# A change to a kernel

A Trainium2 kernel in raw Bass. Each change is traced through the code before it is run; then its result is given, and at the end why.

## The inputs

From the reference program:

~~~python
D_MODEL = 2048
BATCH = 1
SEQ = 256
DEPTH = 2
MEM_LEN = 256
HEAD_DIM = 128
N_MIX_HEADS = 12
N_MEM_HEADS = 4
MIX_WIDTH = N_MIX_HEADS * HEAD_DIM
MEM_WIDTH = N_MEM_HEADS * HEAD_DIM
CAT_WIDTH = MIX_WIDTH + MEM_WIDTH
Q_LORA = 512
KV_LORA = 512
QK_NOPE = 128
QK_ROPE = 64
V_HEAD = HEAD_DIM
ROPE_THETA = 10000.0
Q_BLOCK = 128
MLA_MIX_IN = Q_LORA + KV_LORA + QK_ROPE
MLA_IN = MLA_MIX_IN + MEM_WIDTH
CONV_WIDTH = 4
CHUNK = 64
GDN_MIX_IN = 4 * MIX_WIDTH + 2 * N_MIX_HEADS
GDN_IN = GDN_MIX_IN + MEM_WIDTH
D_FF = 4 * D_MODEL
ALPHA = (2 * DEPTH) ** 0.25
BETA_INIT = (8 * DEPTH) ** -0.25
N_MLA = (DEPTH + 1) // 2
N_GDN = DEPTH // 2
LN_EPS = 1e-5
RMS_EPS = 1e-6
kernel_name = "hybrid_mla_gdn_deepnorm_memory"
_drawn_inputs = setup_inputs
def setup_inputs(seed: int = 0) -> dict:
    key = jax.random.key(seed)
    ks = jax.random.split(key, 24)
    f32 = jnp.float32
    nrm = lambda k, shape, scale: jax.random.normal(k, shape, f32) * scale
    gain = lambda k, shape: 1.0 + 0.02 * jax.random.normal(k, shape, f32)
    offset = jax.random.randint(ks[2], (BATCH, 1), 0, 1024, dtype=jnp.int32)
    positions = (offset + jnp.arange(SEQ, dtype=jnp.int32)[None, :]).astype(jnp.int32)
    dt = jnp.exp(jax.random.uniform(ks[11], (N_GDN, N_MIX_HEADS), f32, np.log(1e-3), np.log(1e-1)))
    return {
        "x": jax.random.normal(ks[0], (BATCH, SEQ, D_MODEL), f32),
        "mem": jax.random.normal(ks[1], (BATCH, MEM_LEN, D_MODEL), f32),
        "positions": positions,
        "mla_w_in": nrm(ks[3], (N_MLA, D_MODEL, MLA_IN), D_MODEL ** -0.5),
        "mla_q_norm": gain(ks[4], (N_MLA, Q_LORA)),
        "mla_w_uq": nrm(ks[5], (N_MLA, Q_LORA, N_MIX_HEADS * (QK_NOPE + QK_ROPE)), Q_LORA ** -0.5),
        "mla_kv_norm": gain(ks[6], (N_MLA, KV_LORA)),
        "mla_w_ukv": nrm(ks[7], (N_MLA, KV_LORA, N_MIX_HEADS * (QK_NOPE + V_HEAD)), KV_LORA ** -0.5),
        "gdn_w_in": nrm(ks[8], (N_GDN, D_MODEL, GDN_IN), D_MODEL ** -0.5),
        "gdn_conv": nrm(ks[9], (N_GDN, CONV_WIDTH, 3 * MIX_WIDTH), CONV_WIDTH ** -0.5),
        "gdn_a_log": jnp.log(jax.random.uniform(ks[10], (N_GDN, N_MIX_HEADS), f32, 1.0, 16.0)),
        "gdn_dt_bias": dt + jnp.log(-jnp.expm1(-dt)),
        "gdn_o_norm": gain(ks[12], (N_GDN, HEAD_DIM)),
        "mem_w_kv": nrm(ks[13], (DEPTH, D_MODEL, 2 * MEM_WIDTH), D_MODEL ** -0.5),
        "w_out": nrm(ks[14], (DEPTH, CAT_WIDTH, D_MODEL), CAT_WIDTH ** -0.5 * BETA_INIT),
        "ln1_g": gain(ks[15], (DEPTH, D_MODEL)),
        "ln1_b": nrm(ks[16], (DEPTH, D_MODEL), 0.02),
        "mlp_w1": nrm(ks[17], (DEPTH, D_MODEL, D_FF), D_MODEL ** -0.5),
        "mlp_w2": nrm(ks[18], (DEPTH, D_FF, D_MODEL), D_FF ** -0.5 * BETA_INIT),
        "ln2_g": gain(ks[19], (DEPTH, D_MODEL)),
        "ln2_b": nrm(ks[20], (DEPTH, D_MODEL), 0.02),
    }
def setup_inputs(seed=0):
    import zlib
    import numpy as np
    out = dict(_drawn_inputs(seed))
    spreads = {}
    factors = {'mla_q_norm': 8.0,
     'mla_kv_norm': 8.0,
     'gdn_o_norm': 29.021,
     'mem': 3.629,
     'mem_w_kv': 3.543}
    for name, (base, spread) in spreads.items():
        noise = np.random.default_rng([zlib.crc32(name.encode()), seed]).standard_normal(out[name].shape)
        drawn = base * np.exp(spread * noise) if base else spread * noise
        out[name] = __import__('jax').numpy.asarray(drawn.astype(out[name].dtype))
    for name, factor in factors.items():
        out[name] = (out[name] * factor).astype(out[name].dtype)
    return out
~~~

## The kernel

This version passes the check below. Parts that the changes do not touch are left out, as marked.

~~~python
from contextlib import ExitStack
import numpy as np
import concourse.bass as bass
from concourse import mybir
F32 = mybir.dt.float32
F32R = mybir.dt.float32r
BF16 = mybir.dt.bfloat16
I32 = mybir.dt.int32
ACT = mybir.ActivationFunctionType
ALU = mybir.AluOpType
AX = mybir.AxisListType
P = 128
D = 2048
S = 256
TT = S // P
KT = D // P
NH = 12
NM = 4
MIXW = NH * P
LORA = 512
ROPE = 64
HR = ROPE // 2
QKD = P + ROPE
# ... lines 24 to 31 left out
NRAW = 4
NSPLIT = 4
CK = 2
CN = 512
PANEL = KT // CK
GROUPS = FF // D
UP = D // CN
# ... lines 39 to 49 left out
STAGES = [
    ("memk0", 1, PANEL), ("memv0", 1, PANEL), ("cq", 1, PANEL), ("ckv", 1, PANEL), ("kr", 1, 1),
    ("qm0", 1, PANEL), ("qrope", 2, 2), ("qnope", 3, 2), ("knope", 3, 2), ("v", 3, 2),
    ("out0", UP, PANEL), ("mlp0", 2 * UP * GROUPS, PANEL),
# ... lines 54 to 57 left out
TURNS = [("mem0", 8), ("x", 8), ("cq", 2), ("ckv", 2), ("ln1_0", 8), ("mem1", 8), ("ln2_0", 8),
         *[(f"gdn{g}", 2) for g in range(HG)], ("ln1_1", 8)]
def positions(stages):
    at, n = {}, 0
    for name, k in stages:
        at[name] = n
        n += k
    return at, n
# ... lines 66 to 75 stand in the diff
    pass
def place(nc):
    b = Buffers()
    base = 16640
    end = 229344
# ... lines 81 to 85 left out
    b.raw, o = at("raw", [P, NRAW, CK, CN], F32, base)
    b.whi, o = at("whi", [P, NSPLIT, CK, CN], F32R, o)
    b.wlo, o = at("wlo", [P, NSPLIT, CK, CN], F32R, o)
    x_region = o
    b.xs, o = at("xs", [P, 2, KT, S], F32R, o)
    b.xh, b.xl = b.xs[:, 0], b.xs[:, 1]
    h_region = o
    b.hh, o = at("hh", [P, KT, S], F32R, o)
    b.hl, o = at("hl", [P, KT, S], F32R, o)
# ... lines 95 to 97 left out
    b.causal, o = at("causal", [P, TT, S], BF16, o)
# ... lines 99 to 135 left out
    b.kb, o = at("kb", quad, F32, o)
    b.kt, o = at("kt", quad, F32, o)
# ... lines 138 to 153 left out
    b.ch, o = at("ch", [P, 8, S], F32R, stage)
    b.cl, o = at("cl", [P, 8, S], F32R, o)
    b.qn, o = at("qn", [P, NH, S], F32, o)
    b.kn, o = at("kn", [P, NH, S], F32, o)
# ... lines 158 to 174 left out
    b.vrows, r = at("vrows", [P, TT, MIXW], F32, x_region)
    b.qrrow, r = at("qrrow", [P, TT, NH, ROPE], F32, r)
# ... lines 177 to 192 left out
        self.lo_ready = signal("lo_ready")
        self.chunk_used = signal("chunk_used")
        self.panel_free = signal("panel_free")
# ... lines 196 to 210 left out
        self.turn_f = signal("turn_f")
# ... lines 212 to 235 left out
        self.rot_done = signal("rot_done")
        self.rot_t = signal("rot_t")
        self.rot_out = signal("rot_out")
# ... lines 239 to 309 left out
        self.pt_out = signal("pt_out")
        self.o_done = signal("o_done")
        self.o_hi = signal("o_hi")
        self.o_lo = signal("o_lo")
        self.mem_part = [self.mem_part0, self.mem_part1, self.mem_part2, self.mem_part3]
        self.raw_ready = [self.raw_ready0, self.raw_ready1, self.raw_ready2, self.raw_ready3]
def build(nc, x, mem, positions_, mla_w_in, mla_q_norm, mla_w_uq, mla_kv_norm, mla_w_ukv, gdn_w_in, gdn_conv,
          gdn_a_log, gdn_dt_bias, gdn_o_norm, mem_w_kv, w_out, ln1_g, ln1_b, mlp_w1, mlp_w2, ln2_g, ln2_b, out):
    with ExitStack() as ctx:
        b = place(nc)
        sem = Semaphores(lambda name: ctx.enter_context(nc.semaphore(name)))
        quad_ps = [ctx.enter_context(nc.psum_tensor(f"quad{i}", [P, 4, 512], F32)) for i in range(2)]
        panel_ps = [quad_ps[i][:, 0:2, :] for i in range(2)]
        turn_ps = [quad_ps[0][:, 2 + i, :] for i in range(2)]
        pt_ps, o_ps = quad_ps[1][:, 2, :], quad_ps[1][:, 3, :]
        block = ctx.enter_context(nc.Block())
        scale_mla = float(QKD) ** -0.5
# ... lines 327 to 333 left out
        def _(sp):
            def load(c, src, off=0):
                slot = c % NRAW
                if c >= NRAW:
                    sp.wait_ge(sem.lo_ready, off + (c - NRAW + 1))
                inc = 32 // len(src)
                for dst, s in src:
                    sp.dma_start(dst(slot), s).then_inc(sem.raw_ready[slot], inc)
            def whole(w, kt, cols):
                return [(lambda slot: b.raw[:, slot],
                         w[kt * P:(kt + CK) * P, cols].rearrange("(t p) n -> p t n", p=P))]
# ... lines 345 to 370 left out
            def mlp(l, name):
                c0 = CHUNK_AT[name]
                with sp.Fori(0, GROUPS) as g:
                    for u in range(UP):
                        for ci in range(PANEL):
                            load(c0 + u * PANEL + ci,
                                 [(lambda slot: b.raw[:, slot],
                                   mlp_w1[l, ci * CK * P:(ci + 1) * CK * P, bass.ds(g * D + u * CN, CN)]
                                   .rearrange("(t p) n -> p t n", p=P))], g * GCH)
                    for u in range(UP):
                        for ci in range(PANEL):
                            load(c0 + (UP + u) * PANEL + ci,
                                 [(lambda slot: b.raw[:, slot],
                                   mlp_w2[l, bass.ds(g * D + ci * CK * P, CK * P), u * CN:(u + 1) * CN]
                                   .rearrange("(t p) n -> p t n", p=P))], g * GCH)
            for ci in range(PANEL):
                load(CHUNK_AT["memk0"] + ci, whole(mem_w_kv[0], ci * CK, slice(0, CN)))
                if ci == NRAW - 1:
                    small_inputs()
            panel(CHUNK_AT["memv0"], mem_w_kv[0], CN)
            panel(CHUNK_AT["cq"], mla_w_in[0], 0)
            panel(CHUNK_AT["ckv"], mla_w_in[0], LORA)
            load(CHUNK_AT["kr"], [(lambda slot: b.raw[:, slot].rearrange("p t (k c) -> p (t k) c", c=ROPE),
                                   mla_w_in[0, :, 2 * LORA:2 * LORA + ROPE].rearrange("(t p) n -> p t n", p=P))])
            panel(CHUNK_AT["qm0"], mla_w_in[0], 2 * LORA + ROPE)
            for name, w, width, nh, lo, hi in (("qrope", mla_w_uq, QKD, 6, P, QKD), ("qnope", mla_w_uq, QKD, 4, 0, P),
                                               ("knope", mla_w_ukv, 2 * P, 4, 0, P), ("v", mla_w_ukv, 2 * P, 4, P, 2 * P)):
# ... lines 398 to 406 stand in the diff
                    gain_rows(ln1_g[0:1, :], ln1_b[0:1, :])
                    sp.dma_start(b.mrow[:, :, :], mem[0].rearrange("(t p) n -> p t n", p=P)).then_inc(sem.mem_in, 16)
                panel(out_chunk("out0", u, 0), w_out[0], u * CN)
            mlp(0, "mlp0")
            sp.wait_ge(sem.z_ready, 1)
            gain_rows(ln2_g[0:1, :], ln2_b[0:1, :])
            panel(CHUNK_AT["memk1"], mem_w_kv[1], 0)
            panel(CHUNK_AT["memv1"], mem_w_kv[1], CN)
            load(CHUNK_AT["ab"], [(lambda slot: b.raw[:, slot].rearrange("p t (k c) -> p (t k) c", c=ROPE),
                                   gdn_w_in[0, :, GDN_AB:GDN_AB + ROPE].rearrange("(t p) n -> p t n", p=P))])
            for g in range(HG):
                for i, n in enumerate("qkvz"):
                    panel(CHUNK_AT[f"{n}{g}"], gdn_w_in[0], i * MIXW + g * CN)
            panel(CHUNK_AT["qm1"], gdn_w_in[0], GDN_QM)
            for u in range(UP):
                if u == 2:
                    sp.wait_ge(sem.o_lo, NH + 2 * NM)
                    gain_rows(ln1_g[1:2, :], ln1_b[1:2, :])
                panel(CHUNK_AT["out1"] + u * PANEL, w_out[1], u * CN)
# ... lines 426 to 428 left out
            for j in range(4):
                for t in range(TT):
                    sp.wait_ge(sem.fin, 2 * j + t + 1)
                    c = slice(j * CN, (j + 1) * CN)
# ... lines 433 to 435 left out
        def _(pe):
            def panel_t(p, c0, chunks, ah, al, ready, off=0, poff=0, part=None):
                ps = panel_ps[p % 2]
                first, after = part or (0, chunks)
                if p >= 2 and first == 0:
                    pe.wait_ge(sem.panel_free, poff + (p - 1))
                for ci in range(first, after):
                    c = c0 + ci
                    slot = c % NSPLIT
                    pe.wait_ge(sem.lo_ready, off + (c + 1))
                    ready(ci)
                    for j in range(4):
                        o = ps[:, j // 2, (j % 2) * S:(j % 2 + 1) * S]
                        cols = slice(j * P, (j + 1) * P)
                        for k in range(CK):
                            kt = ci * CK + k
                            start = ci == 0 and k == 0 and j % 2 == 0
                            stop = ci == chunks - 1 and k == CK - 1
                            nc.tensor.matmul(o, b.whi[:, slot, k, cols], ah[:, kt, :], start=start, stop=False,
                                             skip_group_check=True)
                            nc.tensor.matmul(o, b.whi[:, slot, k, cols], al[:, kt, :], start=False, stop=False,
                                             skip_group_check=True)
                            last = nc.tensor.matmul(o, b.wlo[:, slot, k, cols], ah[:, kt, :], start=False,
                                                    stop=stop, skip_group_check=True)
                    last.then_inc(sem.chunk_used, 1)
            def panel_up(p, c0, ready, off=0, poff=0, part=None):
                ps = quad_ps[p % 2]
                first, after = part or (0, PANEL)
                if first == 0:
                    pe.wait_ge(sem.panel_free, poff + (p - 1))
                for ci in range(first, after):
                    c = c0 + ci
                    slot = c % NSPLIT
                    pe.wait_ge(sem.lo_ready, off + (c + 1))
# ... lines 470 to 484 left out
                    last.then_inc(sem.chunk_used, 1)
            def panel_r(p, c0, chunks, ah, al, ready, n=CN, ck=CK, off=0, poff=0, part=None, ends_rows=False,
                        at=None):
                ps = panel_ps[p % 2]
                first, after = part or (0, chunks)
                if p >= 2 and first == 0:
                    pe.wait_ge(sem.panel_free, poff + (p - 1))
                for ci in range(first, after):
                    c = at(ci) if at else c0 + ci
                    slot = c % NSPLIT
                    pe.wait_ge(sem.lo_ready, off + (c + 1))
                    ready(ci)
                    hi = b.whi[:, slot].rearrange("p t (k c) -> p (t k) c", c=CN * CK // ck)
                    lo = b.wlo[:, slot].rearrange("p t (k c) -> p (t k) c", c=CN * CK // ck)
                    for t in range(TT):
                        for k in range(ck):
                            kt = ci * ck + k
                            toks = slice(t * P, (t + 1) * P)
                            start = ci == 0 and k == 0
                            stop = ci == chunks - 1 and k == ck - 1
                            nc.tensor.matmul(ps[:, t, 0:n], ah[:, kt, toks], hi[:, k, 0:n], start=start, stop=False)
                            nc.tensor.matmul(ps[:, t, 0:n], ah[:, kt, toks], lo[:, k, 0:n], start=False, stop=False)
                            last = nc.tensor.matmul(ps[:, t, 0:n], al[:, kt, toks], hi[:, k, 0:n], start=False,
                                                    stop=stop)
                        if ends_rows and ci == chunks - 1 and t == 0:
                            last.then_inc(sem.half_rows, 1)
                    last.then_inc(sem.chunk_used, 1)
            def panel_short(p, c, ready):
                slot = c % NSPLIT
                pe.wait_ge(sem.panel_free, p - 1)
                pe.wait_ge(sem.lo_ready, c + 1)
# ... lines 516 to 524 left out
                last.then_inc(sem.chunk_used, 1)
# ... lines 526 to 533 left out
            def turn(g, src, kts, bank=None):
                ps = turn_ps[g % 2] if bank is None else bank
                if g >= 2:
                    pe.wait_ge(sem.turn_f, g - 1)
# ... lines 538 to 543 left out
            def after_turn(name, per=CK):
                return lambda ci: pe.wait_ge(sem.turn_lo, TURN_AT[name] + (ci + 1) * per // 2)
# ... lines 546 to 556 left out
            for k in range(2 * PANEL):
                if k < 2 * PANEL - 1:
                    first_turn(k + 1)
                if k < PANEL:
                    panel_t(PANEL_AT["memk0"], CHUNK_AT["memk0"], PANEL, b.hh, b.hl, after_turn("mem0"), part=(k, k + 1))
                else:
                    panel_r(PANEL_AT["memv0"], CHUNK_AT["memv0"], PANEL, b.hh, b.hl, after_turn("mem0"),
                            part=(k - PANEL, k - PANEL + 1))
            pe.wait_ge(sem.vec_in, 16 * 9)
            for i, rows in enumerate((P, 9 + CB, 3 * CB)):
                last = nc.tensor.transpose(pt_ps[:, i * P:i * P + rows], b.vrow[0:rows, i, :], b.ident[0:rows, 0:rows])
            last.then_inc(sem.vec_t, 1)
            panel_r(PANEL_AT["cq"], CHUNK_AT["cq"], PANEL, b.xh, b.xl, after_turn("x"))
            panel_r(PANEL_AT["ckv"], CHUNK_AT["ckv"], PANEL, b.xh, b.xl, after_turn("x"))
            pe.wait_ge(sem.c_norm, 1)
            for k in range(2):
                turn(TURN_AT["cq"] + k, b.cqrow, 2 * k)
            panel_short(PANEL_AT["kr"], CHUNK_AT["kr"], after_turn("x", KT))
            panel_t(PANEL_AT["qm0"], CHUNK_AT["qm0"], PANEL, b.xh, b.xl, after_turn("x"), part=(0, 1))
            pe.wait_ge(sem.vcol_set, 1)
            pe.wait_ge(sem.panel_free, PANEL_AT["kr"] + 1)
            short_rows(b.kcol, sem.kr_t)
            panel_t(PANEL_AT["qm0"], CHUNK_AT["qm0"], PANEL, b.xh, b.xl, after_turn("x"), part=(1, PANEL))
            pe.wait_ge(sem.c_norm, 2)
            for k in range(2):
                turn(TURN_AT["ckv"] + k, b.ckvrow, 2 * k)
            pe.wait_ge(sem.rot_done, 1)
            for t in range(TT):
# ... lines 585 to 603 stand in the diff
                        last = nc.tensor.transpose(
                            pt_ps[:, (i * TT + t) * P:(i * TT + t + 1) * P],
                            b.qrrow[:, t, 2 * pair:2 * pair + 2, :].rearrange("p a c -> p (a c)"), b.ident[:, :])
                last.then_inc(sem.rot_t, 1)
            def scores(n, causal, q, k, rope):
# ... lines 609 to 611 left out
                if causal:
                    nc.tensor.matmul(ps[:, :], b.identb[:, :], b.causal[:, :, :].rearrange("p t s -> p (t s)"),
                                     start=True, stop=False, skip_group_check=True)
                for t in range(TT):
                    toks = slice(t * P, (t + 1) * P)
                    nk = P * (t + 1) if causal else S
                    last = nc.tensor.matmul(ps[:, t * S:t * S + nk], q[:, toks], k[:, 0:nk], start=not causal and t == 0,
                                            stop=not rope, skip_group_check=True)
                    if rope:
                        half, pair = rope
                        last = nc.tensor.matmul(ps[:, t * S:t * S + nk], b.qrt[:, pair, toks], b.krt[:, half, 0:nk],
# ... lines 623 to 629 stand in the diff
                    pe.wait_ge(sem.pt_out, n)
                for i, (kb, t) in enumerate(key_blocks(n)):
                    last = nc.tensor.transpose(pt_ps[:, i * P:(i + 1) * P],
                                               b.prob[:, n % 2, t, kb * P:(kb + 1) * P], b.ident[:, :])
                last.then_inc(sem.pt_done, 1)
            def values(n, v):
                pe.wait_ge(sem.pt_out, n + 1)
                if n >= 1:
                    pe.wait_ge(sem.o_lo, n)
                blocks = key_blocks(n)
                for kb in range(TT):
                    tiles = [t for k, t in blocks if k == kb]
                    i = blocks.index((kb, tiles[0])) * P
# ... lines 643 to 665 stand in the diff
                panel_r(PANEL_AT["out1"], CHUNK_AT["out1"], PANEL, b.hh, b.hl,
                        lambda ci: pe.wait_ge(sem.o_lo, NH + NM + max(0, 2 * ci + 2 - NH)), part=(ci, ci + 1))
            def out1_step(i):
                if i < NH // CK:
                    out1_chunk(i)
                if i == 1:
                    pe.wait_ge(sem.a_o, HG * NC)
                if i == 2:
# ... lines 674 to 684 stand in the diff
            def norm_turns(name, n, first, after):
                for k in range(first, after):
                    if k < 2:
                        pe.wait_ge(sem.ln_first, 2 * n + k + 1)
                    else:
                        pe.wait_ge(sem.ln_n, 2 * 3 * n + 2 * (k // 2))
                    turn(TURN_AT[name] + k, b.z, 2 * k)
            def mlp(l, name, turned, n, after_chunk=None):
                p0, c0 = PANEL_AT[name], CHUNK_AT[name]
                for k in range(PANEL // 2):
                    norm_turns(turned, n, 2 * k, 2 * k + 2)
                    panel_up(p0, c0, after_turn(turned), part=(k, k + 1))
                mlp_group(l, name, turned, 0, PANEL // 2)
                with pe.Fori(1, GROUPS - (after_chunk is not None)) as g:
                    mlp_group(l, name, turned, g)
                if after_chunk is not None:
                    mlp_group(l, name, turned, GROUPS - 1, after_chunk=after_chunk)
            def mlp_group(l, name, turned, g, done=0, after_chunk=None):
                p0, c0 = PANEL_AT[name], CHUNK_AT[name]
                off, poff = g * GCH, g * 2 * UP
                for u in range(UP):
                    panel_up(p0 + u, c0 + u * PANEL, after_turn(turned), off, poff,
                             part=(done if u == 0 else 0, PANEL))
                for u in range(UP):
                    parts = [(0, PANEL)] if after_chunk is None or u < UP - 1 else [(i, i + 1) for i in range(PANEL)]
                    for part in parts:
                        panel_r(p0 + UP + u, c0 + (UP + u) * PANEL, PANEL, b.hh, b.hl,
                                lambda ci: pe.wait_ge(sem.hid_lo, g * UP + (GROUPS * UP * l + ci * CK // UP + 1)),
# ... lines 713 to 745 left out
            def beside(g, i0, n=1):
                for i in range(i0, i0 + n):
                    if i < PANEL:
                        panel_r(PANEL_AT[f"z{g}"], CHUNK_AT[f"z{g}"], PANEL, b.xh, b.xl, after_turn("ln2_0"),
                                part=(i, i + 1))
# ... lines 751 to 753 left out
            def gdn(g):
# ... lines 755 to 757 left out
                for t in tiles:
                    pe.wait_ge(sem.kn_set, g + 1)
                    if g:
                        pe.wait_ge(sem.turn_f, TURN_AT[f"gdn{g}"])
# ... lines 762 to 764 left out
                for t in tiles:
# ... lines 766 to 768 left out
                    each(lambda h, o, s_: nc.tensor.transpose(o, b.kb[:, t, h, :], b.ident[:, :]), side_ps[t], sem.p_kbt)
# ... lines 770 to 868 left out
            pe.wait_ge(sem.panel_free, PANEL_AT["ab"] + 1)
# ... lines 870 to 873 left out
            pe.wait_ge(sem.turn_f, TURN_AT["gdn0"])
# ... lines 875 to 892 left out
            pe.wait_ge(sem.turn_lo, TURN_AT[f"gdn{HG - 1}"])
            pe.wait_ge(sem.panel_free, PANEL_AT["out1"])
# ... lines 895 to 901 left out
        def _(act):
            def split(c, off=0):
                slot = c % NRAW
                uses = chunk_uses(slot, c)
                act.wait_ge(sem.raw_ready[slot], off * (32 // NRAW) + 32 * uses)
                if c >= NSPLIT:
                    act.wait_ge(sem.chunk_used, off + (c - NSPLIT + 1))
                nc.scalar.activation(b.whi[:, c % NSPLIT], b.raw[:, slot], ACT.Copy).then_inc(sem.hi_ready, 1)
            fed = [0]
            def feed(k):
                for _ in range(k):
                    if fed[0] < CHUNKS:
                        split(fed[0])
                        fed[0] += 1
            def panel_end(name, i=0, off=0):
                chunks = {n: c for n, _, c in STAGES}[name]
                c = CHUNK_AT[name] + (i + 1) * chunks
                act.wait_ge(sem.chunk_used, off + c)
            def banks(name, i=0):
                return panel_ps[(PANEL_AT[name] + i) % 2]
            def split_turn(g, dst, kt):
                act.wait_ge(sem.turn_f, g + 1)
                nc.scalar.activation(dst[:, kt:kt + 2, :].rearrange("p k s -> p (k s)"), b.xf[:, g % 2, :],
                                     ACT.Copy).then_inc(sem.turn_hi, 1)
            def take_t(name, i, dst, h0, scale):
                panel_end(name, i)
                for j in range(2):
                    last = nc.scalar.activation(dst[:, h0 + 2 * j:h0 + 2 * j + 2, :].rearrange("p k s -> p (k s)"),
                                                banks(name, i)[:, j, :], ACT.Copy, scale=scale)
                last.then_inc(sem.panel_free, 1)
# ... lines 932 to 956 left out
            last.then_inc(sem.panel_free, 1)
# ... lines 958 to 961 left out
            for name, dst in (("cq", b.cqrow), ("ckv", b.ckvrow)):
                if name == "ckv":
                    feed(PANEL)
                panel_end(name)
                for t in range(TT):
                    last = nc.scalar.activation(dst[:, t, :], banks(name)[:, t, :], ACT.Copy)
                last.then_inc(sem.panel_free, 1)
            for k in range(2):
                split_turn(TURN_AT["cq"] + k, b.ch, 2 * k)
            feed(1)
            panel_end("kr")
            nc.scalar.activation(b.kcol[:, :, :].rearrange("p a s -> p (a s)"), banks("kr")[:, 0, :], ACT.Copy).then_inc(sem.panel_free, 1)
            act.wait_ge(sem.kr_t, 1)
            nc.scalar.activation(b.krow[:, :, :, :].rearrange("p t a c -> p (t a c)"), pt_ps[:, 0:S],
                                 ACT.Copy).then_inc(sem.kr_rows, 1)
            feed(PANEL)
            take_t("qm0", 0, b.qm, 0, scale_mem)
            for k in range(2):
                split_turn(TURN_AT["ckv"] + k, b.ch, 4 + 2 * k)
            act.wait_ge(sem.rot_t, 1)
            act.wait_ge(sem.krt_zero, 1)
            for i in range(2):
# ... lines 984 to 1009 stand in the diff
            def exps(n):
                act.wait_ge(sem.bias_set, n + 1)
                if n >= 2:
                    act.wait_ge(sem.pt_done, n - 1)
                for t in range(TT):
                    last = nc.scalar.activation(b.prob[:, n % 2, t, :], turn_ps[n % 2][:, t * S:(t + 1) * S], ACT.Exp,
                                                bias=b.mx[:, n % 2, t:t + 1], accum_out=b.sums[:, n % 2, t:t + 1])
                last.then_inc(sem.exp_done, 1)
            def probs_out(n):
# ... lines 1019 to 1030 stand in the diff
                        probs_out(i - 2)
                    if i < n0 + n:
# ... lines 1033 to 1042 stand in the diff
                    c = slice(j * CN, (j + 1) * CN)
                    nc.scalar.activation(b.z[:, t, c], b.z[:, t, c], ACT.Identity, bias=b.nmr[:, t:t + 1],
                                         scale=b.rs[:, t:t + 1]).then_inc(sem.ln_n, 1)
            def norm(k, name):
                for j in range(1, 4):
                    norm_block(k, j)
                    for i in (2 * j - 2, 2 * j - 1):
                        split_turn(TURN_AT[name] + i, b.xh, 2 * i)
                for i in (6, 7):
                    split_turn(TURN_AT[name] + i, b.xh, 2 * i)
            def mlp_group(l, name, g, last_group=False, after_split=None):
                c0, off = CHUNK_AT[name], g * GCH
                for u in range(2 * UP):
                    splits = PANEL - NSPLIT if last_group and u == 2 * UP - 1 else PANEL
                    for j in range(splits if u >= UP else PANEL - 1):
                        split(c0 + NSPLIT + u * PANEL + j, off)
                        if after_split is not None and u == 2 * UP - 1:
# ... lines 1060 to 1062 left out
                    panel_end(name, u, off)
                    m = UP * GROUPS * l + u
                    if m:
                        act.wait_ge(sem.panel_free, g * 2 * UP + (PANEL_AT[name] + u))
                    nc.scalar.activation(b.low[:, :, :], quad_ps[(PANEL_AT[name] + u) % 2][:, :, S:2 * S],
                                         ACT.Copy).then_inc(sem.low_out, 1)
                    split(c0 + NSPLIT + u * PANEL + PANEL - 1, off)
                    act.wait_ge(sem.sq_done, g * UP + (m + 1))
                    nc.scalar.activation(b.hh[:, 4 * u:4 * u + 4, :].rearrange("p k s -> p (k s)"),
                                         b.relu[:, u % 2, :], ACT.Copy).then_inc(sem.hid_hi, 1)
# ... lines 1073 to 1082 left out
            act.wait_ge(sem.chunk_used, CHUNK_AT["memk1"])
# ... lines 1084 to 1100 left out
            last.then_inc(sem.panel_free, 1)
            feed(1)
            panel_end("ab")
            nc.scalar.activation(b.abcol[:, :, :].rearrange("p a s -> p (a s)"), banks("ab")[:, 0, :], ACT.Copy).then_inc(sem.panel_free, 1)
            act.wait_ge(sem.ab_t, 1)
            nc.scalar.activation(b.arow[:, :, :], pt_ps[:, 0:S].rearrange("p (t c) -> p t c", t=TT)[:, :, 0:2 * NH],
                                 ACT.Copy).then_inc(sem.ab_rows, 1)
# ... lines 1108 to 1133 left out
            def rows_out(g, i):
# ... lines 1135 to 1140 left out
                last.then_inc(sem.panel_free, 1)
                if i == 2:
                    return
                act.wait_ge(sem.panel_free, PANEL_AT["qkv"[i] + str(g)] + 1)
# ... lines 1145 to 1150 left out
            def z_rows(g):
# ... lines 1152 to 1156 left out
                last.then_inc(sem.panel_free, 1)
                act.wait_ge(sem.panel_free, PANEL_AT[f"z{g}"] + 1)
                nc.scalar.activation(b.th[:, :, :].rearrange("p h s -> p (h s)"),
                                     b.zr[:, :, :, :].rearrange("p t h c -> p (t h c)"), ACT.Tanh).then_inc(sem.z_tanh, 1)
            def bank_out(dst, t, ps, then, scale=1.0):
                nc.scalar.activation(dst[:, t].rearrange("p h c -> p (h c)"), ps[t][:, :], ACT.Copy,
                                     scale=scale).then_inc(then, 1)
            side_ps = [pt_ps, o_ps]
            def gdn(g):
# ... lines 1166 to 1196 left out
                for t in range(TT):
                    act.wait_ge(sem.p_w, n0 + t + 1)
                    bank_out(b.wt, t, turn_ps, sem.a_w, scale=-1.0)
                z_rows(g)
                for j in range(NC):
# ... lines 1202 to 1205 left out
                    nc.scalar.activation(b.orow[r, j // 2].rearrange("p h c -> p (h c)"), side_ps[j // 2][r, :],
                                         ACT.Copy).then_inc(sem.a_o, 1)
# ... lines 1208 to 1242 left out
        def _(dve):
# ... lines 1244 to 1248 left out
            def split(c, off=0):
                dve.wait_ge(sem.hi_ready, off + (c + 1))
                nc.vector.tensor_tensor(b.wlo[:, c % NSPLIT], b.raw[:, c % NRAW], b.whi[:, c % NSPLIT].bitcast(F32),
                                        ALU.subtract).then_inc(sem.lo_ready, 1)
            fed = [0]
            def feed(k):
                for _ in range(k):
                    if fed[0] < CHUNKS:
                        split(fed[0])
                        fed[0] += 1
            def turn_out(g, kt, gain=None, bias=None, bank=None):
# ... lines 1260 to 1263 left out
                if gain is None:
                    nc.vector.tensor_copy(b.xf[:, g % 2, :], ps[:, :]).then_inc(sem.turn_f, 1)
# ... lines 1266 to 1274 left out
                last.then_inc(sem.turn_f, 1)
# ... lines 1276 to 1331 left out
            def row_norm(i, name, row):
                dve.wait_ge(sem.panel_free, PANEL_AT[name] + 1)
# ... lines 1334 to 1340 left out
            row_norm(0, "cq", b.cqrow)
            feed(PANEL)
            for k in range(2):
                turn_out(TURN_AT["cq"] + k, 2 * k, gain=lambda kt: vcol(1, kt))
            row_norm(1, "ckv", b.ckvrow)
            feed(1)
# ... lines 1347 to 1353 stand in the diff
                    dve.wait_ge(sem.exp_done, n - 1)
                nc.vector.tensor_reduce(b.mx[:, n % 2, :], turn_ps[n % 2][:, :].rearrange("p (t s) -> p t s", t=TT), AX.X,
                                        ALU.max, negate=True).then_inc(sem.bias_set, 1)
            def divide(n):
                dve.wait_ge(sem.exp_done, n + 1)
                link(nc.vector.reciprocal(b.rinv[:, n % 2, :], b.sums[:, n % 2, :]))
                for t in range(TT):
                    last = nc.vector.tensor_scalar(b.prob[:, n % 2, t, :], b.prob[:, n % 2, t, :],
                                                   b.rinv[:, n % 2, t:t + 1], None, ALU.mult)
# ... lines 1363 to 1369 stand in the diff
                for i in range(n0, n0 + n + 3):
                    if i < n0 + n:
                        maxima(i)
                    if n0 <= i - 1 < n0 + n:
                        divide(i - 1)
                    at(i - n0)
                    if i - 3 >= n0:
                        head_lo(i - 3)
                    if fed_from <= i - n0 < fed_from + fed_steps:
                        feed(1)
            def add(name, u, t, c, first):
                ps = panel_ps[(PANEL_AT[name] + u) % 2][:, t, :]
# ... lines 1382 to 1385 left out
            def panel_cols(u):
                return slice(u % UP * CN, (u % UP + 1) * CN)
            def all_used(name, u, g):
                if name == "out0":
                    dve.wait_ge(sem.chunk_used, out_chunk(name, u, PANEL - 1) + 1)
                    return
                chunks = {n: c for n, _, c in STAGES}[name]
                dve.wait_ge(sem.chunk_used, g * GCH + (CHUNK_AT[name] + (u + 1) * chunks))
            def add_rows(name, u, g=0, first=True, stats=True):
# ... lines 1395 to 1397 left out
                last.then_inc(sem.panel_free, 1)
                if not stats:
                    return
                dve.wait_ge(sem.panel_free, g * 2 * UP + (PANEL_AT[name] + u + 1))
                for t in range(TT):
                    nc.vector.bn_stats(b.stats[:, t, u % UP, :], b.z[:, t, panel_cols(u)])
            def last_rows(name, u, halves, g=0, first=True):
                for t in range(TT):
# ... lines 1406 to 1410 left out
                    if t == TT - 1:
                        nc.vector.engine_nop().then_inc(sem.panel_free, 1)
# ... lines 1413 to 1418 left out
            def norm_first(n):
                dve.wait_ge(sem.ln_rs, n + 1)
                for i in range(2):
                    for t in range(TT):
                        c = slice(i * S, (i + 1) * S)
# ... lines 1424 to 1428 left out
            def residual(n, i):
# ... lines 1430 to 1434 left out
                c = slice(i % 2 * (D // 2), (i % 2 + 1) * (D // 2))
                zc = b.z[:, i // 2 % 2, c]
                ins = nc.vector.tensor_tensor(zc, zc, b.gb[:, i // 4, c], ALU.mult if i < 4 else ALU.add)
                if i == 3:
                    steps[0] += 1
# ... lines 1440 to 1447 stand in the diff
            feed(PANEL - 1)
            add_rows("out0", 2)
            feed(1)
            feed(PANEL - 1)
            last_rows("out0", UP - 1, 1)
            feed(1)
            norm_first(0)
            def norm_out(name, l, which, splits=False):
                def gained(i):
                    g = TURN_AT[name] + i
                    dve.wait_ge(sem.turned, g + 1)
                    dve.wait_ge(sem.turn_lo, g - 1)
                    for k in range(2):
                        kt = 2 * i + k
                        c = slice(k * S, (k + 1) * S)
# ... lines 1463 to 1465 left out
                    last.then_inc(sem.turn_f, 1)
                def low(i):
                    g = TURN_AT[name] + i
# ... lines 1469 to 1479 left out
            def mlp_group(l, name, g, first=False, stats=False, last_group=False, after_split=None):
                c0, off = CHUNK_AT[name], g * GCH
                for u in range(2 * UP):
# ... lines 1483 to 1490 left out
                    if u < UP:
# ... lines 1492 to 1495 left out
                        nc.vector.tensor_tensor(s_.rearrange("p (k s) -> p k s", s=S),
                                                quad_ps[(PANEL_AT[name] + u) % 2][:, :, 0:S], b.low[:, :, :],
                                                ALU.add).then_inc(sem.panel_free, 1)
                        dve.wait_ge(sem.panel_free, g * 2 * UP + (PANEL_AT[name] + u + 1))
# ... lines 1500 to 1590 left out
            def heads(x_):
# ... lines 1592 to 1599 left out
            def unit_rows(g):
# ... lines 1601 to 1604 left out
                times(b.kb[:, :, :, :], b.kr[:, :, :, :], per_head(b.beta, g)).then_inc(sem.kb_set, 1)
            def gdn(g):
# ... lines 1607 to 1617 left out
                dve.wait_ge(sem.panel_free, PANEL_AT[f"v{g}"] + 1)
# ... lines 1619 to 1687 left out
                nc.vector.tensor_reduce(b.ss[:, 2, :], heads(b.nt), AX.X, ALU.add).then_inc(sem.o_ss, 1)
# ... lines 1689 to 1749 left out
        def _(pool):
# ... lines 1751 to 1804 left out
            nc.gpsimd.engine_nop().then_inc(sem.rot_done, 1)
            for k in range(2):
                turn_lo(TURN_AT["ckv"] + k, b.ch, b.cl, 4 + 2 * k)
            pool.wait_ge(sem.panel_free, PANEL_AT["qnope"])
            for t in range(TT):
                ins = rotate(b.qrrow[:, t, :, 0:HR], b.qrrow[:, t, :, HR:ROPE], t, NH, b.qrrow[:, t, :, 0:HR],
                             b.qrrow[:, t, :, HR:ROPE])
                ins.then_inc(sem.rot_done, 1)
                pool.wait_ge(sem.rot_done, 2 + t)
# ... lines 1814 to 1897 left out
~~~

## The check

Each version is built for the chip and then run in the instruction-level simulator with its race detector on. The run must end, and the outputs must be finite and agree with the reference within bounds. A version can fail by a data race, a semaphore race, a deadlock, NaN or inf, wrong values, a read of memory that it has not written, or a refusal by the build. The simulator fills memory that was never written with NaN and refuses most reads of bytes that still belong to an earlier tile.

## Change 1, to the kernel above

~~~diff
--- before.py
+++ after.py
@@ -66,10 +66,18 @@
 PANEL_AT, PANELS = positions([(n, p) for n, p, _ in STAGES])
 CHUNK_AT, CHUNKS = positions([(n, p * c) for n, p, c in STAGES])
 TURN_AT, NTURNS = positions(TURNS)
-def out_chunk(name, u, ci):
+OUT0_ORDER = list(range(NH // CK, PANEL)) + list(range(NH // CK))
+def out_chunk(name, u, i):
     if u < 2:
-        return CHUNK_AT[name] + 2 * ci + u
-    return CHUNK_AT[name] + u * PANEL + ci
+        return CHUNK_AT[name] + 2 * i + u
+    return CHUNK_AT[name] + u * PANEL + i
+def head_tile(n):
+    return NH + n if n < NM else n - NM
+LATENT_STEPS = {0: [("qrope", 0), ("qrope", 1)], 1: [("qnope", 0), ("qnope", 1)], 2: [("qnope", 2), ("knope", 0)],
+                3: [("knope", 1), ("knope", 2)], 4: [("v", 0)], 5: [("v", 1)], 6: [("v", 2)]}
+OUT0_STEP = len(LATENT_STEPS)
+OUT0_BESIDE = NH + NM + 3 - OUT0_STEP
+ROTATED_STEPS = [2, 6, 9]
 def chunk_uses(slot, c):
     return (c - slot) // NRAW + 1
 class Buffers:
@@ -398,9 +406,9 @@
                 for i in range(NH // nh):
                     for ci in range(2):
                         load(CHUNK_AT[name] + 2 * i + ci, heads_of(w[0], ci * CK, width, i * nh, nh, lo, hi))
-            for ci in range(PANEL):
+            for i, ci in enumerate(OUT0_ORDER):
                 for u in range(2):
-                    load(out_chunk("out0", u, ci), whole(w_out[0], ci * CK, slice(u * CN, (u + 1) * CN)))
+                    load(out_chunk("out0", u, i), whole(w_out[0], ci * CK, slice(u * CN, (u + 1) * CN)))
             for u in range(2, UP):
                 if u == 3:
                     sp.wait_ge(sem.o_lo, NH + NM)
@@ -585,19 +593,18 @@
                 last = nc.tensor.transpose(pt_ps[:, t * P:(t + 1) * P],
                                            b.krot[:, t].rearrange("p a c -> p (a c)"), b.ident[:, :])
             last.then_inc(sem.rot_t, 1)
-            for i in range(2):
-                panel_r(PANEL_AT["qrope"] + i, CHUNK_AT["qrope"] + 2 * i, 2, b.ch, b.cl, after_turn("cq"), n=6 * ROPE)
-            for i in range(3):
-                panel_t(PANEL_AT["qnope"] + i, CHUNK_AT["qnope"] + 2 * i, 2, b.ch, b.cl, after_turn("cq"))
-            for i in range(3):
-                panel_t(PANEL_AT["knope"] + i, CHUNK_AT["knope"] + 2 * i, 2, b.ch[:, 4:8, :], b.cl[:, 4:8, :],
-                        after_turn("ckv"))
-            for i in range(3):
-                panel_r(PANEL_AT["v"] + i, CHUNK_AT["v"] + 2 * i, 2, b.ch[:, 4:8, :], b.cl[:, 4:8, :],
-                        after_turn("ckv"))
-            pe.wait_ge(sem.rot_done, 3)
-            for g in range(3):
-                pe.wait_ge(sem.rot_out, g + 1)
+            def latent_panel(name, i):
+                p, c = PANEL_AT[name] + i, CHUNK_AT[name] + 2 * i
+                if name == "qrope":
+                    panel_r(p, c, 2, b.ch, b.cl, after_turn("cq"), n=6 * ROPE)
+                elif name == "qnope":
+                    panel_t(p, c, 2, b.ch, b.cl, after_turn("cq"))
+                elif name == "knope":
+                    panel_t(p, c, 2, b.ch[:, 4:8, :], b.cl[:, 4:8, :], after_turn("ckv"))
+                else:
+                    panel_r(p, c, 2, b.ch[:, 4:8, :], b.cl[:, 4:8, :], after_turn("ckv"))
+            def turn_rotated(g):
+                pe.wait_ge(sem.rot_done, 3)
                 for i in range(2):
                     for t in range(TT):
                         pair = 2 * g + i
@@ -623,7 +630,7 @@
                                                 start=False, stop=True, skip_group_check=True)
                 last.then_inc(sem.scored, 1)
             def key_blocks(n):
-                return [(kb, t) for kb in range(TT) for t in range(TT) if n >= NH or t >= kb]
+                return [(kb, t) for kb in range(TT) for t in range(TT) if not NM <= n < NM + NH or t >= kb]
             def turn_probs(n):
                 pe.wait_ge(sem.norm_done, n + 1)
                 if n >= 1:
@@ -643,23 +650,56 @@
                     last = nc.tensor.matmul(o_ps[:, tiles[0] * P:S], v(kb), b.probt[:, n % 2, i:i + len(tiles) * P],
                                             start=kb == 0, stop=kb == TT - 1, skip_group_check=True)
                 last.then_inc(sem.o_done, 1)
-            def attention(n0, heads, between):
+            def attention(n0, heads, between, after=lambda i: None):
                 n = len(heads)
                 for i in range(n + 3):
                     if i < n:
+                        if heads[i]["ready"] is not None:
+                            pe.wait_ge(sem.panel_free, heads[i]["ready"])
                         scores(n0 + i, heads[i]["causal"], heads[i]["q"], heads[i]["k"], heads[i]["rope"])
                     between(i)
                     if 2 <= i < n + 2:
                         turn_probs(n0 + i - 2)
                     if i >= 3:
+                        if heads[i - 3]["v_ready"] is not None:
+                            pe.wait_ge(sem.panel_free, heads[i - 3]["v_ready"])
                         values(n0 + i - 3, heads[i - 3]["v"])
-            pe.wait_ge(sem.rot_out, 4)
+                    after(i)
             pe.wait_ge(sem.const_set, 2)
-            pe.wait_ge(sem.panel_free, PANEL_AT["out0"])
             def out0_chunk(j):
-                u, ci = j % 2, j // 2
-                panel_r(PANEL_AT["out0"] + u, None, PANEL, b.hh, b.hl, lambda ci: pe.wait_ge(sem.o_lo, 2 * ci + 2),
-                        part=(ci, ci + 1), at=lambda ci: out_chunk("out0", u, ci))
+                u, i = j % 2, j // 2
+                if j == 0:
+                    pe.wait_ge(sem.panel_free, PANEL_AT["out0"])
+                ci = OUT0_ORDER[i]
+                pe.wait_ge(sem.o_lo, max(0, 2 * ci + 2 - NH) if ci >= NH // CK else NM + 2 * ci + 2)
+                p = PANEL_AT["out0"] + u
+                if i == 0:
+                    pe.wait_ge(sem.panel_free, p - 1)
+                c = out_chunk("out0", u, i)
+                slot = c % NSPLIT
+                pe.wait_ge(sem.lo_ready, c + 1)
+                for t in range(TT):
+                    for k in range(CK):
+                        kt = ci * CK + k
+                        toks = slice(t * P, (t + 1) * P)
+                        o = panel_ps[p % 2][:, t, :]
+                        nc.tensor.matmul(o, b.hh[:, kt, toks], b.whi[:, slot, k, :], start=i == 0 and k == 0, stop=False)
+                        nc.tensor.matmul(o, b.hh[:, kt, toks], b.wlo[:, slot, k, :], start=False, stop=False)
+                        last = nc.tensor.matmul(o, b.hl[:, kt, toks], b.whi[:, slot, k, :], start=False,
+                                                stop=i == PANEL - 1 and k == CK - 1)
+                last.then_inc(sem.chunk_used, 1)
+            def latent_step(i):
+                for name, k in LATENT_STEPS.get(i, []):
+                    latent_panel(name, k)
+                if i >= OUT0_STEP:
+                    out0_chunk(i - OUT0_STEP)
+                if i - 1 in ROTATED_STEPS:
+                    pe.wait_ge(sem.rot_out, ROTATED_STEPS.index(i - 1) + 2)
+            def rotated_step(i):
+                if i in ROTATED_STEPS:
+                    g = ROTATED_STEPS.index(i)
+                    pe.wait_ge(sem.pt_out, i - 1)
+                    turn_rotated(g)
             def out1_chunk(ci):
                 if 2 * ci >= 2 * GH:
                     pe.wait_ge(sem.turn_lo, TURN_AT["ln1_1"])
@@ -674,11 +714,13 @@
                     pe.wait_ge(sem.panel_free, PANEL_AT["qm1"] + 1)
                     turn_rows(HG - 1, [panel_ps[PANEL_AT["qm1"] % 2][:, k, :] for k in range(2)])
             mem_heads = [dict(causal=False, q=b.qm[:, h, :], k=b.km[:, h, :], rope=None,
+                              ready=PANEL_AT["qm0"] + 1, v_ready=None,
                               v=lambda kb, h=h: b.vm[:, kb, h * P:(h + 1) * P]) for h in range(NM)]
-            attention(0, [dict(causal=True, q=b.qn[:, h, :], k=b.kn[:, h, :], rope=(h % 2, h // 2),
-                               v=lambda kb, h=h: b.vrows[:, kb, h * P:(h + 1) * P]) for h in range(NH)] + mem_heads,
-                      lambda i: out0_chunk(i - 5) if i >= 5 else None)
-            for j in range(NH + NM - 2, 2 * PANEL):
+            attention(0, mem_heads + [dict(causal=True, q=b.qn[:, h, :], k=b.kn[:, h, :], rope=(h % 2, h // 2),
+                                           ready=PANEL_AT["v"], v_ready=PANEL_AT["v"] + h // 4 + 1,
+                                           v=lambda kb, h=h: b.vrows[:, kb, h * P:(h + 1) * P]) for h in range(NH)],
+                      latent_step, rotated_step)
+            for j in range(OUT0_BESIDE, 2 * PANEL):
                 out0_chunk(j)
             for u in range(2, UP):
                 panel_r(PANEL_AT["out0"] + u, out_chunk("out0", u, 0), PANEL, b.hh, b.hl, lambda ci: None, ends_rows=u == UP - 1)
@@ -984,26 +1026,23 @@
                 r = slice(i * ROPE, (i + 1) * ROPE)
                 last = nc.scalar.activation(b.krt[r, i, :], pt_ps[r, 0:S], ACT.Copy)
             last.then_inc(sem.rot_out, 1)
-            for i in range(2):
+            def latent_out(name, i):
                 feed(2)
-                panel_end("qrope", i)
-                for t in range(TT):
-                    last = nc.scalar.activation(b.qrrow[:, t, 6 * i:6 * i + 6, :].rearrange("p h c -> p (h c)"),
-                                                banks("qrope", i)[:, t, 0:6 * ROPE], ACT.Copy, scale=scale_mla)
+                if name == "qnope":
+                    take_t(name, i, b.qn, 4 * i, scale_mla)
+                    return
+                if name == "knope":
+                    take_t(name, i, b.kn, 4 * i, 1.0)
+                    return
+                panel_end(name, i)
+                for t in range(TT):
+                    if name == "qrope":
+                        last = nc.scalar.activation(b.qrrow[:, t, 6 * i:6 * i + 6, :].rearrange("p h c -> p (h c)"),
+                                                    banks(name, i)[:, t, 0:6 * ROPE], ACT.Copy, scale=scale_mla)
+                    else:
+                        last = nc.scalar.activation(b.vrows[:, t, i * CN:(i + 1) * CN], banks(name, i)[:, t, :], ACT.Copy)
                 last.then_inc(sem.panel_free, 1)
-            for i in range(3):
-                feed(2)
-                take_t("qnope", i, b.qn, 4 * i, scale_mla)
-            for i in range(3):
-                feed(2)
-                take_t("knope", i, b.kn, 4 * i, 1.0)
-            for i in range(3):
-                feed(2)
-                panel_end("v", i)
-                for t in range(TT):
-                    last = nc.scalar.activation(b.vrows[:, t, i * CN:(i + 1) * CN], banks("v", i)[:, t, :], ACT.Copy)
-                last.then_inc(sem.panel_free, 1)
-            for g in range(3):
+            def rotated_out(g):
                 act.wait_ge(sem.rot_t, g + 2)
                 nc.scalar.activation(b.qrt[:, 2 * g:2 * g + 2, :].rearrange("p k s -> p (k s)"), pt_ps[:, :],
                                      ACT.Copy).then_inc(sem.rot_out, 1)
@@ -1019,12 +1058,12 @@
                 act.wait_ge(sem.pt_done, n + 1)
                 if n >= 2:
                     act.wait_ge(sem.o_done, n - 1)
-                width = 2 * S if n >= NH else 2 * S - P
+                width = 2 * S - P if NM <= n < NM + NH else 2 * S
                 nc.scalar.activation(b.probt[:, n % 2, 0:width], pt_ps[:, 0:width], ACT.Copy).then_inc(sem.pt_out, 1)
             def head_hi(n):
                 act.wait_ge(sem.o_done, n + 1)
-                nc.scalar.activation(b.hh[:, n if n < KT else n - NM, :], o_ps[:, 0:S], ACT.Copy).then_inc(sem.o_hi, 1)
-            def attention(n0, n, fed_from, fed_steps, at=lambda i: None):
+                nc.scalar.activation(b.hh[:, head_tile(n % KT), :], o_ps[:, 0:S], ACT.Copy).then_inc(sem.o_hi, 1)
+            def attention(n0, n, fed_from, fed_steps, at=lambda i: None, after=lambda i: None):
                 for i in range(n0, n0 + n + 3):
                     at(i - n0)
                     if n0 <= i - 2 < n0 + n:
@@ -1033,10 +1072,17 @@
                         exps(i)
                     if i - 3 >= n0:
                         head_hi(i - 3)
+                    after(i - n0)
                     if fed_from <= i - n0 < fed_from + fed_steps:
                         feed(1)
-            attention(0, NH + NM, 5, NH + NM - 2)
-            feed(UP * PANEL - (NH + NM - 2))
+            def latent_step(i):
+                for name, k in LATENT_STEPS.get(i, []):
+                    latent_out(name, k)
+            def rotated_step(i):
+                if i in ROTATED_STEPS:
+                    rotated_out(ROTATED_STEPS.index(i))
+            attention(0, NH + NM, OUT0_STEP, OUT0_BESIDE, latent_step, rotated_step)
+            feed(UP * PANEL - OUT0_BESIDE)
             def norm_block(k, j):
                 act.wait_ge(sem.ln_nmr, k + 1)
                 for t in range(TT):
@@ -1347,7 +1393,6 @@
             feed(PANEL)
             for k in range(2):
                 turn_out(TURN_AT["ckv"] + k, 2 * k, gain=lambda kt: vcol(1, 4 + kt))
-            feed(2 * (2 + 3 + 3 + 3))
             def maxima(n):
                 dve.wait_ge(sem.scored, n + 1)
                 if n >= 2:
@@ -1363,7 +1408,7 @@
                 last.then_inc(sem.norm_done, 1)
             def head_lo(n):
                 dve.wait_ge(sem.o_hi, n + 1)
-                kt = n if n < KT else n - NM
+                kt = head_tile(n % KT)
                 nc.vector.tensor_tensor(b.hl[:, kt, :], o_ps[:, 0:S], b.hh[:, kt, :].bitcast(F32),
                                         ALU.subtract).then_inc(sem.o_lo, 1)
             def attention(n0, n, fed_from, fed_steps, at=lambda i: None):
@@ -1440,8 +1485,8 @@
                     ins.then_inc(sem.dve_step, 1)
                 if i == 7:
                     ins.then_inc(sem.z_ready, 1)
-            attention(0, NH + NM, 5, NH + NM - 2)
-            feed(1)
+            attention(0, NH + NM, OUT0_STEP, OUT0_BESIDE, lambda i: feed(2 * len(LATENT_STEPS.get(i, []))))
+            feed(2 * PANEL - 1 - OUT0_BESIDE)
             add_rows("out0", 0)
             feed(1)
             add_rows("out0", 1)
~~~

### Trace

1. Hunks in order.
 - Helpers: `OUT0_ORDER` = [6,7,0..5]; `head_tile` sends heads 0..3 to tiles 12..15 and 4..15 to 0..11; `LATENT_STEPS`; `OUT0_STEP` = 7; `OUT0_BESIDE` = 12+4+3-7 = 12; `ROTATED_STEPS` = [2,6,9].
 - SP: the first two out0 panels load in `OUT0_ORDER`.
 - PE: qrope, qnope, knope and v panels move inside attention. `turn_rotated` becomes an after-step. The waits `rot_out` 1..4 and `PANEL_AT["out0"]` before attention go, some replaced per head or step. `key_blocks` and `out0_chunk` are renumbered. Memory heads come first.
 - ACT: `latent_out` and `rotated_out` inside attention; `probt` width and the `hh` tile follow the new numbering.
 - DVE: `feed(22)` becomes per-step feeds; the `hl` tile and feed counts change.

2. Numbers. Panels: cq 2, ckv 3, kr 4, qm0 5, qrope 6-7, qnope 8-10, knope 11-13, v 14-16, out0 17-20. Chunks: qm0 33-40, qrope 41-44, qnope 45-50, knope 51-56, v 57-62, out0 63-94. Turns: mem0 0-7, x 8-15, cq 16-17, ckv 18-19.

3. SP and PE chunk order. PE takes `u, i = j % 2, j // 2` at chunk 63+2i+u and contracts rows `ci = OUT0_ORDER[i]`; SP loads the same `ci` at that chunk. The first trip is j=0: chunk 63, ci=6, `hh` tiles 12,13, `o_lo` ≥ 2, which are memory heads 0,1. At j=4, ci=0, `o_lo` ≥ 6 covers heads 4,5. At j=15, ci=5, `o_lo` ≥ 16. `OUT0_BESIDE` 12 covers j 0..11 at steps 7..18; the loop after covers 12..15. Consistent.

4. Head numbering. `key_blocks` gives n=0..3 and 16..19 four blocks (512 columns) and n=4..15 three (384); the ACT width agrees. `head_tile(16 % 16)` = 12, the old tile for the second attention. This closes.

5. Feed counts. ACT totals 12+20 = 32. DVE has 12+3 before `add_rows("out0", 0)`, matching the old 14+1. Since `mlp_group` splits from `c0 + NSPLIT`, both engines run four chunks ahead at out0, and the matching totals carry that lead back to the start of attention: chunks 41-44 are already split there.

6. Does step 0 deadlock? PE issues `scores(0)`, then qrope 0, whose chunks are split already. ACT's `feed(2)` takes chunks 45,46 and needs `chunk_used` 42,43, given by qrope 0. DVE's `maxima(0)` needs only `scored` 1. Step 2: `turn_probs(0)` needs `norm_done` 1 from `divide(0)` at DVE step 1, after ACT step 0. Step 7: `out0_chunk(0)` needs `lo_ready` 64, within the lead. No cycle in the printed lines.

7. `pt_ps`. `turn_rotated(0)` waits `pe.wait_ge(sem.pt_out, i - 1)` = 1 after `turn_probs(0)`; PE step 3 waits `rot_out` 2 before `turn_probs(1)`. At step 6 it is `pt_out` 5 after head 4, at step 9 `pt_out` 8 after head 7; `rot_out` 3 and 4 are waited at steps 7 and 10. The earlier krt copy is before `exps(0)` on ACT's FIFO, and `turn_probs(0)` follows `exps(0)` through `norm_done`. Ordered.

8. Are `qrt`, `qn`, `kn` and `vrows` ready? MLA head h scores at step 4+h. Pairs 0,1 are waited at step 3, pairs 2,3 at 7 (first used at 8), pairs 4,5 at 10 (first used at 12). `ready=PANEL_AT["v"]` = 14 means knope is out. `v_ready` for h=0 is 15, the v0 panel. `turn_rotated` keeps `rot_done` 3. These reads are covered.

9. Now the removed blocks and their waits. Formerly knope and v used `after_turn("ckv")`, and `rot_done` 3 and `rot_out` followed, all before `scores(0)`. Which wait now orders `scores(0)` against the earlier tenants of its bank? `maxima` and `exps` read `turn_ps[n % 2]`, so `scores(0)` writes `turn_ps[0]` and `scores(1)` writes `turn_ps[1]`. Their last tenants are the ckv turns: 18 in bank 0, 19 in bank 1. DVE empties them in `turn_out(TURN_AT["ckv"] + k, ...)`, raising `turn_f` to 19 and 20.

10. PE waits between turn 18 and `scores(0)`: turn 19 waits `turn_f` ≥ g-1 = 18, which covers only turn 17. `rot_done` 1 is raised by Pool before its `turn_lo(TURN_AT["ckv"] + k, ...)`, for the kr rotation, so nothing printed ties it to turn 18. `panel_free` ≥ 6 is ACT's `take_t("qm0", ...)`, which precedes its `split_turn(TURN_AT["ckv"] + k, ...)`. None of these implies `turn_f` 19. The setter of `const_set` is not printed.

11. Could `lo_ready` help? The last one PE consumed before `scores(0)` is 41 (qm0). DVE feeds that before the ckv turn-outs. For `scores(1)`, qrope uses chunks 41-44, already split ahead of those turn-outs by step 5, and `after_turn("cq")` asks only for cq turns. So bank 1 also has no printed edge.

12. The lines opening `scores` (609-611) are left out, so a wait there cannot be excluded. The old callers gave no visible need for a `turn_f` wait there, because the latent panels supplied the edge. The Trainium skill's PSUM page says TensorE writing a bank while VectorE reads the same bank and quadrant is a collision whatever the addresses; the engines have separate streams, so PE may start head 0 while DVE still reads turn 18.

13. Weighing. Renumbering, chunk order, `pt_ps`, rotated pairs and feed counts hold. Aliases of the attention buffers in unprinted placement stay unknown. The strongest fault is the lost ordering of `scores(0)` (and `scores(1)`) behind the DVE reads of the ckv turns in `turn_ps`. Being first in the new schedule, it is expected to be reported as a data race on that PSUM bank, subject to the unseen lines of `scores`.

Verdict before the run: it fails with a data race (chance of passing: 30 in 100).

### Result

The version failed with a data race.

~~~text
PsumBankConflict: PSUM bank conflict (core 0): PE WRITE(quad0) and the earlier DVE READ(quad0) both use PSUM bank 2, partitions 0-31, and nothing orders them: the earlier instruction is DVE instruction #113 and engine PE is only synchronized with DVE instructions through #107.
Prior Instruction I-16959 : DVE TensorScalarPtr out=[dt.float32@xf_69_set+256:[[1024, 128], [1, 256]]] in=[dt.float32@quad0_set+1280:[[2048, 128], [1, 256]], dt.float32@vcol_60_set+133:[[384, 128], [1, 1]]] op0=AluOpType.mult reverse0=False op1=AluOpType.bypass reverse1=False apply_transpose=False is_tensor_scalar_addr=False is_scalar_tensor_tensor=False is_tensor_tensor_scan=False negate_second_output=False  update:S[turn_f]++1
Current Instruction I-2704 :  PE Matmult wait:S[panel_free]>=6 out=[dt.float32@quad0_set+1024:[[2048, 128], [1, 256]]] in=[dt.float32@km_70_set:[[1024, 128], [1, 256]], dt.float32@qm_72_set:[[1024, 128], [1, 128]]] start_tensor_calc=True stop_tensor_calc=True tile_size=(128, 128) tile_position=(0, 0) 
~~~

## Trying a fix

Steps 9 and 10 found it: bank 2 of `quad0` is `turn_ps[0]`, DVE #113 with `vcol_60_set+133` is turn 18's second multiply, and `panel_free` 6 does not cover it. PE needs `turn_f` 20 before both first heads; one wait before `attention` serves both banks.

~~~diff
--- before.py
+++ after.py
@@ -667,4 +667,5 @@
                     after(i)
             pe.wait_ge(sem.const_set, 2)
+            pe.wait_ge(sem.turn_f, TURN_AT["ckv"] + 2)
             def out0_chunk(j):
                 u, i = j % 2, j // 2
~~~

`turn_f` 20 comes after DVE's reads of turns 18 and 19, so `scores(0)` and `scores(1)` find both banks drained. DVE, ACT and Pool reach those turns before their attention steps, so the wait closes no cycle in the printed lines. The main risk is the left-out placement: `prob`, `probt` or a small buffer may share bytes with `ch`, `cl` or another latent-phase buffer that now lives longer. That keeps the odds moderate. Chance of passing: 68 in 100.

The patched version passed the check.

The run confirms that `turn_f` 20 orders both first heads behind DVE's reads, though the patched version was not run on a chip. It cures the fault and keeps the new schedule. It gives up one overlap: `scores(0)` also waits for turn 19, which used the other bank. The feared sharing of bytes in the left-out placement was a guess; no such fault was reported. That bank 1 alone would have raced was not tested.

## Why change 1 failed

The deciding rule is the message's, and the Trainium skill's PSUM page agrees: a TensorE write and a VectorE read of one bank and quadrant collide if they run at the same time, with mostly wrong reads and status 1004. Before the change, DVE's `feed(2 * (2 + 3 + 3 + 3))` stood after the ckv `turn_out` calls, so PE's `lo_ready` waits from chunk 45 on ordered both turns before attention. The change moved those panels and feeds into the attention steps, behind `scores(0)`, so that wait no longer came first. Hardware results could be wrong whenever the two accesses overlap.

The trace in hindsight. Steps 9 and 10 decided it, and both hold. The recount agrees: ckv turns 18 and 19, 45 chunks split before attention (99 - 54), and `o_lo` waits of 2, 6 and 16 for `out0_chunk` 0, 4 and 15.

Step 12 rested on the left-out opening of `scores`, and step 10 on the left-out setter of `const_set`; the message settles that neither ordered turn 18 before this write. The gap of step 11, turn 19 in bank 1, was not reported; it is likely real, and the same wait closes it. The feeds, `pt_ps` and rotated pairs of steps 5 to 8 agree with the patched version, which passed with only this wait added.

To carry over. When work is moved out from between two users of a PSUM bank, list which waits inside the moved block ordered the earlier reader before the next writer (here `lo_ready` on later chunks), and check that some wait still orders the new first writer after that reader. It may be on the reader's own semaphore or on one that is raised only after the read is done, as `lo_ready` was here.
